# A change to a kernel

A Trainium2 kernel in raw Bass. Each change is traced through the code before it is run; then its result is given, and at the end why.

## The inputs

From the reference program:

~~~python
D_MODEL = 1024
BATCH = 1
SEQ = 256
DEPTH = 2
N_MIXERS = 2
SB_HEADS = 16
SB_HEAD_DIM = D_MODEL // SB_HEADS
SB_BLOCK = 128
RET_HEADS = 4
RET_QK_DIM = D_MODEL // RET_HEADS
RET_V_DIM = 2 * D_MODEL // RET_HEADS
RET_CHUNK = 128
ROPE_BASE = 10000.0
MLP_HIDDEN = 4 * D_MODEL
RMS_EPS = 1e-6
GN_EPS = 1e-6
N_SB_LAYERS = (DEPTH + N_MIXERS - 1) // N_MIXERS
N_RET_LAYERS = DEPTH // N_MIXERS
F32 = jnp.float32
N_A_LAYERS = DEPTH // 2
N_B_LAYERS = DEPTH - N_A_LAYERS
EPS = 1e-6
NEG_INF = -1e30
ROPE_THETA = 10000.0
GLA_HEADS = 4
GLA_DK = D_MODEL // (2 * GLA_HEADS)
GLA_DV = D_MODEL // GLA_HEADS
GLA_GATE_RANK = 16
GLA_TAU = 16.0
GLA_CHUNK = 64
GLA_IN = 2 * GLA_HEADS * GLA_DK + 2 * GLA_HEADS * GLA_DV + GLA_GATE_RANK
NSA_HEADS = 16
NSA_KV_HEADS = 4
NSA_GROUP = NSA_HEADS // NSA_KV_HEADS
NSA_HEAD_DIM = D_MODEL // NSA_HEADS
CMP_BLOCK = 32
CMP_STRIDE = 16
CMP_HIDDEN = 4 * NSA_HEAD_DIM
SEL_BLOCK = 64
SEL_TOPK = 16
WINDOW = 512
NSA_QCHUNK = 32
FFN_DIM = 2816
def setup_inputs(seed=0):
    out = dict(first_inputs(seed))
    for name, value in second_inputs(seed + 1).items():
        if name != "x":
            out[name + "_2"] = value
    return out
def setup_inputs(seed=0):
    import zlib
    import numpy as np
    out = dict(_drawn_inputs(seed))
    spreads = {}
    factors = {'norm_ffn_2': 3.129,
     'gla_norm_2': 4.837,
     'kv_norm_2': 8.0,
     'cmp_pe_k_2': 64.0,
     'cmp_pe_v_2': 64.0,
     'ffn_conv_b_2': 3.095,
     'norm_final_2': 8.678}
    for name, (base, spread) in spreads.items():
        noise = np.random.default_rng([zlib.crc32(name.encode()), seed]).standard_normal(out[name].shape)
        drawn = base * np.exp(spread * noise) if base else spread * noise
        out[name] = __import__('jax').numpy.asarray(drawn.astype(out[name].dtype))
    for name, factor in factors.items():
        out[name] = (out[name] * factor).astype(out[name].dtype)
    return out
~~~

## The kernel

This version passes the check below. Parts that the changes do not touch are left out, as marked.

~~~python
import numpy as np
import concourse.bass as bass
from concourse import mybir
F32 = mybir.dt.float32
F32R = mybir.dt.float32r
I32 = mybir.dt.int32
ALU = mybir.AluOpType
ACT = mybir.ActivationFunctionType
AX = mybir.AxisListType
T = 256
D = 1024
P = 128
TT = T // P
KT = D // P
PIECE = 2048
RING = 3
EPS = 1e-6
NEG = -1e30
SB_HEADS, RET_HEADS, GLA_HEADS, NSA_HEADS, NSA_KV = 16, 4, 4, 16, 4
# ... lines 20 to 22 left out
CMP = 16
# ... lines 24 to 32 left out
S_ID = S_ALPHA + 512
S_TOTAL = S_ID + P
N_LOW = KT * 16
N_GATE = KT * 48
N_TOTAL = N_LOW + N_GATE + 80
TAB = 1100
# ... lines 39 to 41 left out
C_RCOS, C_RSIN, C_SWAP, C_CAUSAL = 0, T, 2 * T, 2 * T + P
C_CADD = C_CAUSAL + 384
C_CMUL = C_CADD + TT * CMP
C_BD = C_CMUL + TT * CMP
# ... lines 46 to 51 left out
G_NSA = 161
G_END = 212
ARENA = 17408
def build(nc, ws, small, narrow, tables, decay, rows, x_in, out):
    from contextlib import ExitStack
    ctx = ExitStack()
    with ctx:
        def sb(name, shape, dt=F32):
            return ctx.enter_context(nc.sbuf_tensor(name, shape, dt))
        def sem(name):
            return ctx.enter_context(nc.semaphore(name))
# ... lines 63 to 65 left out
        x_hi, x_lo = sb("x_hi", [P, KT, T], F32R), sb("x_lo", [P, KT, T], F32R)
        y_hi, y_lo = sb("y_hi", [P, 12, T], F32R), sb("y_lo", [P, 12, T], F32R)
        n_hi, n_lo = sb("n_hi", [P, N_TOTAL], F32R), sb("n_lo", [P, N_TOTAL], F32R)
        sm = sb("sm", [P, S_TOTAL])
        tab = sb("tab", [P, TAB])
# ... lines 71 to 74 left out
        ps = ctx.enter_context(nc.psum_tensor("ps", [P, 8, 512], F32))
        ident = sm[:, S_ID:S_ID + P]
# ... lines 77 to 80 left out
        def region(at, *dims):
            n = int(np.prod(dims))
            assert at + n <= ARENA, (at, n)
            v = arena[:, at:at + n]
            if len(dims) == 2:
                v = v.rearrange("p (a b) -> p a b", b=dims[1])
            if len(dims) == 3:
                v = v.rearrange("p (a b c) -> p a b c", b=dims[1], c=dims[2])
            return v
# ... lines 90 to 96 left out
        rt_q, rt_k = region(0, KT, T), region(2048, KT, T)
        rt_v, rt_g = region(4096, TT, 2 * D), region(8192, TT, 2 * D)
        rt_s = region(12288, RET_HEADS, 384)
        rt_c, rt_n = region(13824, 2, 512), region(14848, 2, 512)
        rt_decay = region(15872, DECAY)
        gl_q, gl_k = region(0, 4, T), region(1024, 4, T)
        gl_v, gl_r = region(2048, TT, D), region(4096, TT, D)
        gl_c, gl_x, gl_l = region(6144, 4, T), region(7168, 4, T), region(8192, 4, T)
        gl_w = [region(9216 + 1024 * j, 4, T) for j in range(8)]
        gl_a = [region(8192, 4, P), region(8192 + 512, 4, P)]
        gl_across = gl_x[:, 0:2, :].rearrange("p a (b c) -> p (a b) c", c=P)
        gl_low = gl_l[0:16, 0, :]
        ns_raw = region(2048, 2, NSA_KV, T)
        ns_x = region(4096, 2, 16, 60)
        ns_t2 = region(4096, 2, T)
# ... lines 112 to 118 stand in the diff
        ns_f = region(7216, 2, 2, 2)
        ns_cm, ns_cl = region(7232, TT, 16), region(7264, TT, 16)
        ns_vbd = region(7296, 2, 8, 64)
# ... lines 122 to 130 stand in the diff
        ns_xl = y_lo[:, 0:8, :].rearrange("p a t -> p (a t)")[:, 0:1920].rearrange("p (i l n) -> p i l n", i=2, n=60)
        ns_xhf, ns_xlf = (y[:, 0:8, :].rearrange("p a t -> p (a t)") for y in (y_hi, y_lo))
        loaded = sem("small_loaded")
        x_loaded = [sem(f"x_loaded{t}") for t in range(TT)]
        half_done = sem("first_token_tile_done")
        tab_in, row_in = sem("tables_loaded"), sem("row_loaded")
        weights_in = [sem(f"weights_in{s}") for s in range(RING)]
        hi_ready, lo_ready = sem("piece_hi"), sem("piece_lo")
        done = sem("piece_done")
        n_ready = sem("narrow_split")
        ss_ready, ms_ready, rstd_ready = sem("sumsq_ready"), sem("meansq_ready"), sem("rstd_ready")
        xs_ready, xt_done = sem("xs_ready"), sem("norm_transposed")
        xT_hi, xT_lo = sem("xT_hi"), sem("xT_lo")
        h_ready = sem("h_ready")
        pow_ready = sem("power_ready")
        act_step, dve_step = sem("act_step"), sem("dve_step")
        stored = sem("stored")
        class Evac:
            def __init__(self, name):
                self.freed = sem(name + "_unit_freed")
        def bank(u):
            return 4 + u % 3
# ... lines 153 to 183 left out
        sb_u, rt_u, gl_u, ns_u = Evac("sb"), Evac("ret"), Evac("gla"), Evac("nsa")
        sbz, sbc, sbe, sbl, sbm = sem("sb_z"), sem("sb_clipped"), sem("sb_exp"), sem("sb_log"), sem("sb_softplus")
        sbs, sbt, sbx, sba, sbo, sbv = (sem("sb_masked"), sem("sb_summed"), sem("sb_weights"), sem("sb_wmasked"),
                                        sem("sb_out"), sem("sb_out_copied"))
        mlp_s = [(sem(f"mlp{i}_freed"), sem(f"mlp{i}_hidden"), sem(f"mlp{i}_hi"), sem(f"mlp{i}_square")) for i in range(2)]
        y_h = sem("sb_out_hi")
        ffn_s = [(sem(f"ffn{i}_freed"), sem(f"ffn{i}_hidden"), sem(f"ffn{i}_base"), sem(f"ffn{i}_tap"),
                  sem(f"ffn{i}_silu"), sem(f"ffn{i}_product"), sem(f"ffn{i}_hi")) for i in range(2)]
        rt_qk, rt_sc, rt_dec, rt_o, rt_of, rt_ms, rt_rs, rt_yr, rt_tr, rt_ya, rt_yd = (
            sem("ret_qk"), sem("ret_scores"), sem("ret_decayed"), sem("ret_o"), sem("ret_o_free"),
            sem("ret_var"), sem("ret_rstd"), sem("ret_y"), sem("ret_transposed"), sem("ret_yT_hi"), sem("ret_yT_lo"))
        gl_pj, gl_x_r, gl_e, gl_lg, gl_df, gl_ex, gl_wr, gl_lv, gl_cp, gl_o, gl_s, gl_m, gl_p, gl_yr, gl_tr, gl_ya, gl_yd, gl_rg = (
            sem("gla_small_proj"), sem("gla_logit"), sem("gla_exp"), sem("gla_log"), sem("gla_diff"), sem("gla_decay"),
# ... lines 197 to 202 stand in the diff
            sem("nsa_tanh"), sem("nsa_gelu"), sem("nsa_cmp_kv"), sem("nsa_kc"), sem("nsa_vbd"), sem("nsa_roped"))
        ns_kdr, ns_cq, ns_ci, ns_ce, ns_cpr, ns_ct, ns_cc = (
            sem("nsa_kd"), sem("nsa_cmp_scores"), sem("nsa_cmp_shifted"), sem("nsa_cmp_exp"), sem("nsa_cmp_p"),
            sem("nsa_cmp_pT"), sem("nsa_cmp_pT_copied"))
        ns_qk, ns_add, ns_mx, ns_ex, ns_co, ns_pr, ns_tp, ns_tc, ns_o, ns_oc, ns_ot, ns_oa, ns_od = (
            sem("nsa_scores"), sem("nsa_masked"), sem("nsa_max"), sem("nsa_exp"), sem("nsa_coef"), sem("nsa_p"),
            sem("nsa_pT"), sem("nsa_pT_copied"), sem("nsa_o"), sem("nsa_o_copied"), sem("nsa_oT"),
            sem("nsa_oT_hi"), sem("nsa_oT_lo"))
        block = ctx.enter_context(nc.Block())
        @block.sync
        def _(sp):
            for t in range(TT):
                sp.dma_start(h[:, t, :], x_in[t * P:(t + 1) * P, :]).then_inc(x_loaded[t], 16)
            def stream(g, turn=None):
                if turn is not None or g >= RING:
                    sp.wait_ge(lo_ready, plus(g - RING + 1, turn, RING))
                src = ws[g] if turn is None else ws[bass.ds(turn * RING + g, 1), :, :].rearrange("a p n -> p (a n)")
                sp.dma_start(ring[:, g % RING, :], src).then_inc(weights_in[g % RING], 16)
# ... lines 221 to 231 left out
            sp.wait_ge(stored, 16 * TT)
        @block.gpsimd
        def _(pool):
            gp = nc.gpsimd
            gp.memset(power[:, :], -0.5).then_inc(pow_ready, 1)
            pool.wait_ge(pow_ready, 1)
            def norm_power(n):
                for t in range(TT):
                    pool.wait_ge(ms_ready, 2 * n + t + 1)
                    gp.tensor_tensor(rstd[:, t:t + 1], msq[:, t:t + 1], power[:, 0:1], ALU.pow).then_inc(rstd_ready, 1)
# ... lines 242 to 259 left out
            for u in range(8):
                dst = rt_q if u < 4 else rt_k
# ... lines 262 to 265 left out
                gp.tensor_tensor(v[:, 1, :], b[:, 0:T], a[:, T:2 * T], ALU.add).then_inc(rt_qk, 1)
            pool.wait_ge(rt_ms, 1)
            gp.tensor_tensor(rs8, ms8, power[:, 0:8], ALU.pow).then_inc(rt_rs, 1)
# ... lines 269 to 272 left out
            for t in range(TT):
                pool.wait_ge(gl_sl, t + 1)
                gp.tensor_tensor(gl_r[:, t, :], gl_r[:, t, :], rowg[:, :], ALU.mult).then_inc(gl_rg, 1)
            pool.wait_ge(gl_m, 1)
            gp.tensor_tensor(rs8, ms8, power[:, 0:8], ALU.pow).then_inc(gl_p, 1)
            norm_power(6)
            def ffn(n):
                freed, ready, base, tap, sl, pr, hh = ffn_s[n]
                st = ffn_h[n]
                def up(c, turn):
                    for u in (2 * c, 2 * c + 1):
                        pool.wait_ge(sl, plus(u + 1, turn, 6))
                        gp.tensor_tensor(prod[:, u % 2, :], silu[:, u % 2, :], conv[:, u % 2, 1, :], ALU.mult)\
                          .then_inc(pr, 1)
                        pool.wait_ge(hh, plus(u + 1, turn, 6))
                        i = 4 * (c % 3) + u % 2
                        gp.tensor_tensor(y_lo[:, i, :], prod[:, u % 2, :], y_hi[:, i, :].bitcast(F32), ALU.subtract)\
                          .then_inc(ready, 1)
# ... lines 291 to 296 stand in the diff
                    v = ns_s[:, it % 3, :, P * t:P * t + P * (t + 1)]
                    f = ns_f[:, it % 2, :, t:t + 1].broadcast_to([P, 2, P * (t + 1)])
                    r = gp.tensor_tensor(v, v, f, ALU.mult)
                r.then_inc(ns_pr, 1)
            norm_power(8)
            ffn(1)
            norm_power(9)
        @block.tensor
        def _(pe):
            mm = nc.tensor.matmul
            def norm(n):
                for t in range(TT):
# ... lines 309 to 315 left out
            def x_tiles(n, k):
                if k % 2 == 0:
                    pe.wait_ge(xT_lo, 4 * XT_OF[n] + k // 2 + 1)
            def split(g, turn=None, each=0):
                pe.wait_ge(lo_ready, plus(g + 1, turn, each))
            def mm3(o, lh, ll, rh, rl, start, stop):
                mm(o, lh, rh, start=start, stop=False, skip_group_check=True)
                mm(o, lh, rl, start=False, stop=False, skip_group_check=True)
                return mm(o, ll, rh, start=False, stop=stop, skip_group_check=True)
            def transposed(g, u, freed, first=None, turn=None, each=0, units=0):
                split(g, turn, each)
                if u >= 3:
                    pe.wait_ge(freed, plus(u - 2, turn, units))
                s = g % RING
                for j in range(2):
                    for k in range(KT):
                        if first is not None and j == 0:
                            x_tiles(first, k)
                        c = k * 256 + j * P
                        r = mm3(ps[:, bank(u), j * T:(j + 1) * T], w_hi[:, s, c:c + P], w_lo[:, s, c:c + P],
                                x_hi[:, k, :], x_lo[:, k, :], k == 0, k == KT - 1)
                r.then_inc(done, 1)
# ... lines 338 to 385 left out
            def sb_z_(p):
                if p == 0:
                    pe.wait_ge(tab_in, 16)
# ... lines 389 to 391 left out
                for i in range(2):
                    b, o = 4 + 2 * (p % 2) + i, 64 * i
                    mm(ps[:, b, 0:T], sb_k[o:o + 64, p, 0:P], sb_q[o:o + 64, p, :], start=True, stop=True,
                       skip_group_check=True)
                    r = mm(ps[:, b, T:384], sb_k[o:o + 64, p, P:T], sb_q[o:o + 64, p, P:T], start=False, stop=True,
                           skip_group_check=True)
# ... lines 398 to 521 left out
            for u in range(4):
                transposed(G_NSA + u, u, ns_u.freed, first=7 if u == 0 else None)
            natural(G_NSA + 4, 4, ns_u.freed)
            pe.wait_ge(ns_u.freed, 6)
            norm("7b")
            pe.wait_ge(ns_xr, 2)
            for i in range(2):
                for e in range(2):
                    g = G_NSA + 6 + 2 * i + e
                    split(g)
                    s = g % RING
                    for l in range(8):
                        w, x = l * 256, (16 * i + 8 * e + l) * 60
# ... lines 535 to 595 stand in the diff
                    pe.wait_ge(ns_kdr, 2)
                    pe.wait_ge(ns_qrr, 4)
                else:
                    pe.wait_ge(ns_add, it)
                for i in range(2):
                    o = 64 * i
                    kd = ns_kd[o:o + 64, br, pr // 2, :]
                    q = ns_qr[o:o + 64, pr, :]
                    mm(ps[:, 4 + i, 0:P], q[:, 0:P], kd[:, 0:P], start=True, stop=True)
                    r = mm(ps[:, 4 + i, P:384], q[:, P:T], kd, start=True, stop=True)
                r.then_inc(ns_qk, 1)
            def ns_t_(it):
                pe.wait_ge(ns_pr, it + 1)
                for i in range(2):
                    for j in range(3):
                        r = nc.tensor.transpose(ps[:, 6 + i, j * P:(j + 1) * P],
                                                ns_s[:, it % 3, i, j * P:(j + 1) * P], ident)
                r.then_inc(ns_tp, 1)
            def ns_pv_(it):
                br, pr = it // 8, it % 8
                pe.wait_ge(ns_tc, it + 1)
                for i in range(2):
                    hd = 2 * pr + i
# ... lines 619 to 627 stand in the diff
                return r
            ns_qk_(0)
            ns_qk_(1)
            for it in range(16):
                if it + 2 < 16:
# ... lines 633 to 639 stand in the diff
                transpose_pair(4 + g, ns_on, g).then_inc(ns_ot, 1)
            for i in range(4):
                pe.wait_ge(ns_od, i + 1)
                accumulate(G_NSA + 14 + i, (2 * i, 2 * i + 1), i == 0, i == 3)
            norm(8)
            hidden(8, ffn_h[1], ffn_s[1][0], ffn_s[1][1])
        @block.scalar
        def _(act):
            A = nc.scalar.activation
# ... lines 649 to 651 left out
            act.dma_start(tab[:, :], tables[0]).then_inc(tab_in, 16)
            act.dma_start(rowg[:, :], rows[0:1, :].partition_broadcast(P)).then_inc(row_in, 16)
            def link(ins):
                steps[0] += 1
                ins.then_inc(act_step, 1)
                act.wait_ge(act_step, steps[0])
            def sumsq(n):
                for t in range(TT):
# ... lines 660 to 663 left out
                    A(xs[:, t, :], h[:, t, :], ACT.Square, accum_out=ssq[:, t:t + 1]).then_inc(ss_ready, 1)
            def hi(g, turn=None, each=0):
                s = g % RING
                act.wait_ge(weights_in[s], 16 * (g // RING + 1) + (0 if turn is None else turn * (16 * each // RING)))
                A(w_hi[:, s, :], ring[:, s, :], ACT.Copy).then_inc(hi_ready, 1)
            def refill(g, turn=None, each=0):
                if g + RING < G_END:
                    act.wait_ge(done, plus(g + 1, turn, each))
                    hi(g + RING, turn, each)
# ... lines 673 to 684 left out
            def evac(u, g, dst, freed, func=ACT.Copy, scale=1.0, after=None):
                if after is not None:
                    act.wait_ge(freed, after)
                act.wait_ge(done, g + 1)
                A(dst, ps[:, bank(u), :], func, scale=scale).then_inc(freed, 1)
            def mlp(n):
                freed, ready, hh, sq = mlp_s[n]
                st = mlp_h[n]
                def up(c, turn):
                    for u in (2 * c, 2 * c + 1):
# ... lines 695 to 698 left out
                        A(relu[:, u % 2, :], ps[:, bank(u), :], ACT.Relu).then_inc(freed, 1)
# ... lines 700 to 708 left out
            def ffn(n):
                freed, ready, base, tap, sl, pr, hh = ffn_s[n]
# ... lines 711 to 715 left out
                def up(c, turn):
                    for u in (2 * c, 2 * c + 1):
# ... lines 718 to 721 left out
                        for e in range(2):
                            r = A(conv[:, u % 2, e, :], ps[:, bank(u), e * T:(e + 1) * T], ACT.Identity,
                                  scale=par(u, 4 + e, turn), bias=par(u, 6 + e, turn))
# ... lines 725 to 727 left out
                        A(silu[:, u % 2, :], conv[:, u % 2, 0, :], ACT.Silu).then_inc(sl, 1)
                        act.wait_ge(pr, plus(u + 1, turn, 6))
                        A(y_hi[:, 4 * (c % 3) + u % 2, :], prod[:, u % 2, :], ACT.Copy).then_inc(hh, 1)
# ... lines 731 to 740 left out
            A(n_hi[:, :], narrow_raw, ACT.Copy).then_inc(n_ready, 1)
            for u in range(8):
                if u == 4:
                    act.wait_ge(n_ready, 2)
                evac(u, G_SB + u, (sb_q if u < 4 else sb_k)[:, 2 * (u % 4):2 * (u % 4) + 2, :], sb_u.freed,
                     scale=0.125 if u < 4 else 1.0)
# ... lines 747 to 752 left out
            def sb_soft(p):
                e = sb_e[:, p % 2, :, :]
                act.wait_ge(sbc, p + 1)
                A(e, e, ACT.Exp).then_inc(sbe, 1)
                act.wait_ge(sbe, p + 1)
                A(e, e, ACT.Ln, bias=1.0).then_inc(sbl, 1)
            def sb_hi(p):
                act.wait_ge(sbo, p + 1)
                A(y_hi[:, p, :], ps[:, p % 2, 0:T], ACT.Copy).then_inc(y_h, 1)
            sb_soft(0)
            sb_soft(1)
            for p in range(8):
                act.wait_ge(sbt, p + 1)
                b = 4 + 2 * (p % 2)
                A(sb_a[:, p % 2, :, :], ps[:, b:b + 2, 0:384], ACT.Exp).then_inc(sbx, 1)
# ... lines 768 to 776 left out
            act.dma_start(tab[:, :], tables[1]).then_inc(tab_in, 16)
            act.dma_start(rt_decay, decay).then_inc(tab_in, 16)
# ... lines 779 to 790 left out
            for i in range(8):
                v = rt_g[:, i % 2, (i // 2) * 512:(i // 2 + 1) * 512]
                act.wait_ge(rt_of, i + 1)
                A(v, v, ACT.Copy, scale=rs8[:, i:i + 1]).then_inc(rt_yr, 1)
# ... lines 795 to 806 left out
            act.dma_start(tab[:, :], tables[2]).then_inc(tab_in, 16)
# ... lines 808 to 814 left out
            for u in range(1, 5):
                dst = (gl_q if u < 3 else gl_k)[:, 2 * ((u - 1) % 2):2 * ((u - 1) % 2) + 2, :]
# ... lines 817 to 819 left out
            A(gl_l[:, :, :], gl_l[:, :, :], ACT.Exp).then_inc(gl_e, 1)
            act.wait_ge(gl_e, 1)
            A(gl_l[:, :, :], gl_l[:, :, :], ACT.Ln, bias=1.0).then_inc(gl_lg, 1)
            for j in range(8):
# ... lines 824 to 826 left out
                A(w, w, ACT.Exp, scale=-1.0 / 16.0).then_inc(gl_ex, 1)
# ... lines 828 to 833 left out
            for t in range(TT):
                act.wait_ge(gl_u.freed, 15)
                A(gl_r[:, t, :], gl_r[:, t, :], ACT.Silu).then_inc(gl_sl, 1)
# ... lines 837 to 843 left out
            for g in range(4):
                act.wait_ge(gl_tr, g + 1)
                A(y_hi[:, 2 * g:2 * g + 2, :], ps[:, g, :].rearrange("p (a t) -> p a t", t=T), ACT.Copy).then_inc(gl_ya, 1)
# ... lines 847 to 850 left out
            act.dma_start(tab[:, :], tables[3]).then_inc(tab_in, 16)
# ... lines 852 to 855 left out
            for u in range(2):
                act.wait_ge(done, G_NSA + u + 1)
                for o in range(2):
                    src = ps[64 * o:64 * o + 64, bank(u), :].rearrange("p (a t) -> p a t", t=T)
                    A(ns_raw[0:64, u, o:o + 3:2, :], src, ACT.Copy)
                    r = A(ns_raw[64:128, u, o:o + 3:2, 0:T - 1], src[:, :, 1:T], ACT.Copy)
                r.then_inc(ns_u.freed, 1)
                refill(G_NSA + u)
            for u in range(2, 4):
                evac(u, G_NSA + u, ns_k[:, u - 2, :, :], ns_u.freed)
                refill(G_NSA + u)
            refill(G_NSA + 4)
            for t in range(TT):
                evac(4 + t, G_NSA + 5, ns_v[:, t, :], ns_u.freed)
            for i in range(2):
                act.wait_ge(ns_xf, i + 1)
                A(ns_xh[:, i, :, :], ns_x[:, i, :, :], ACT.Copy).then_inc(ns_xhr, 1)
            refill(G_NSA + 5)
            norm_tiles("7b")
            for i in range(2):
                refill(G_NSA + 6 + 2 * i)
# ... lines 877 to 886 stand in the diff
                        A(ns_h[:, i, :, 0:60], x, ACT.Square).then_inc(ns_sq, 1)
# ... lines 888 to 905 stand in the diff
                    for t in range(2):
                        v = ns_s[:, it % 3, i, P * t:P * t + P * (t + 1)]
                        r = A(v, v, ACT.Exp, bias=ns_m[:, it % 2, i, t:t + 1], accum_out=ns_l[:, it % 2, i, t:t + 1])
                r.then_inc(ns_ex, 1)
            def ns_copy(it):
                act.wait_ge(ns_tp, it + 1)
                A(ns_p[:, it % 2, :, :], ps[:, 6:8, 0:384], ACT.Copy).then_inc(ns_tc, 1)
            ns_exp(0)
# ... lines 914 to 921 stand in the diff
                A(y_hi[:, 2 * g:2 * g + 2, :], ps[:, 4 + g, :].rearrange("p (a t) -> p a t", t=T), ACT.Copy)\
                    .then_inc(ns_oa, 1)
            for i in range(3):
                refill(G_NSA + 14 + i)
            norm(8, G_NSA + 17)
            ffn(1)
            sumsq(9)
        @block.vector
        def _(dve):
            V = nc.vector
            steps, residuals = [0], [0]
            def link(ins):
                steps[0] += 1
                ins.then_inc(dve_step, 1)
                dve.wait_ge(dve_step, steps[0])
            def mean_square(n, t):
                dve.wait_ge(ss_ready, 2 * n + t + 1)
                V.tensor_scalar(msq[:, t:t + 1], ssq[:, t:t + 1], 1.0 / D, EPS, ALU.mult, ALU.add).then_inc(ms_ready, 1)
            def lo(g, turn=None, each=0):
                s = g % RING
                dve.wait_ge(hi_ready, plus(g + 1, turn, each))
                V.tensor_tensor(w_lo[:, s, :], ring[:, s, :], w_hi[:, s, :].bitcast(F32), ALU.subtract).then_inc(lo_ready, 1)
            def refill(g, turn=None, each=0):
                if g + RING < G_END:
                    lo(g + RING, turn, each)
# ... lines 947 to 955 left out
            def scaled(n):
                for t in range(TT):
# ... lines 958 to 960 left out
                    V.tensor_scalar(xs[:, t, :], h[:, t, :], rstd[:, t:t + 1], None, ALU.mult).then_inc(xs_ready, 1)
# ... lines 962 to 966 left out
            def y_pair(i, b, ready):
                V.tensor_tensor(y_lo[:, i:i + 2, :], ps[:, b, :].rearrange("p (a t) -> p a t", t=T),
                                y_hi[:, i:i + 2, :].bitcast(F32), ALU.subtract).then_inc(ready, 1)
            def natural_norm(n, row, dst, ready):
                dve.wait_ge(row_in, 16 * (row + 1))
                for t in range(TT):
# ... lines 973 to 975 left out
                    V.scalar_tensor_tensor(dst[:, t, :], h[:, t, :], rstd[:, t:t + 1], rowg[:, :],
                                           ALU.mult, ALU.mult).then_inc(ready, 1)
            def residual(n, g):
                for j in range(4):
# ... lines 980 to 986 left out
                    V.tensor_tensor(v, ps[:, j, :], v, ALU.add).then_inc(h_ready, 1)
            def mlp(n):
                freed, ready, hh, sq = mlp_s[n]
                st = mlp_h[n]
                def up(c, turn):
                    for u in (2 * c, 2 * c + 1):
                        dve.wait_ge(freed, plus(u + 1, turn, 6))
                        v = relu[:, u % 2, :]
                        V.tensor_tensor(square[:, u % 2, :], v, v, ALU.mult).then_inc(sq, 1)
# ... lines 996 to 998 left out
                        V.tensor_tensor(y_lo[:, i:i + 2, :], square[:, u % 2, :].rearrange("p (a t) -> p a t", t=T),
                                        y_hi[:, i:i + 2, :].bitcast(F32), ALU.subtract).then_inc(ready, 1)
# ... lines 1001 to 1006 left out
            def ffn(n):
                freed, ready, base, tap, sl, pr, hh = ffn_s[n]
# ... lines 1009 to 1013 left out
                def up(c, turn):
                    for u in (2 * c, 2 * c + 1):
                        dve.wait_ge(base, plus(u + 1, turn, 6))
                        for e in range(2):
                            v = conv[:, u % 2, e, 1:T]
                            V.scalar_tensor_tensor(v, ps[:, bank(u), e * T:(e + 1) * T - 1], par(u, 2 + e, turn), v,
                                                   ALU.mult, ALU.add).then_inc(tap, 1)
# ... lines 1021 to 1040 left out
            V.tensor_tensor(n_lo[:, :], narrow_raw, n_hi[:, :].bitcast(F32), ALU.subtract).then_inc(n_ready, 1)
# ... lines 1042 to 1050 left out
            def out_copy(p):
                dve.wait_ge(y_h, p + 1)
                V.tensor_tensor(y_lo[:, p, :], ps[:, p % 2, 0:T], y_hi[:, p, :].bitcast(F32), ALU.subtract).then_inc(sbv, 1)
# ... lines 1054 to 1073 left out
            dve.wait_ge(tab_in, 48)
            cos = tab[:, C_COS:C_COS + T].unsqueeze(1).broadcast_to([P, 2, T])
            sin = tab[:, C_SIN:C_SIN + T].unsqueeze(1).broadcast_to([P, 2, T])
            for u in range(8):
# ... lines 1078 to 1080 left out
                src = ps[:, bank(u), :].rearrange("p (a t) -> p a t", t=T)
# ... lines 1082 to 1087 left out
            for hd in range(RET_HEADS):
                dve.wait_ge(rt_sc, hd + 1)
                c = 384 * hd
                V.tensor_tensor(rt_s[:, hd, :], ps[:, 4 + hd, 0:384], rt_decay[:, c:c + 384], ALU.mult).then_inc(rt_dec, 1)
            for i in range(8):
# ... lines 1093 to 1096 left out
                V.scalar_tensor_tensor(v, ps[:, i % 4, :], mv[:, i, 0:1], v, ALU.subtract, ALU.mult).then_inc(rt_of, 1)
            V.tensor_scalar(ms8, mv[:, :, 1], EPS, None, ALU.add).then_inc(rt_ms, 1)
# ... lines 1099 to 1139 left out
            for j in range(8):
                n = 2 << j
                c = flat.rearrange("p (b n) -> p b n", n=n)
                V.tensor_tensor(level(gl_w[j], j), c, c[:, :, n // 2 - 1:n // 2].broadcast_to([P, 4 * T // n, n]),
                                ALU.subtract).then_inc(gl_df, 1)
                if j == 3:
                    refill(G_GLA + 4)
            for j in range(8):
# ... lines 1148 to 1151 left out
                V.tensor_tensor(w[:, :, n // 2:n], w[:, :, n // 2:n], level(gl_q, j)[:, :, n // 2:n],
                                ALU.mult).then_inc(gl_wr, 1)
                if j < 7:
                    refill(G_GLA + 5 + j)
            dve.wait_ge(tab_in, 64)
# ... lines 1157 to 1167 left out
            V.tensor_scalar(ms8, ss8, 1.0 / 256, EPS, ALU.mult, ALU.add).then_inc(gl_m, 1)
# ... lines 1169 to 1187 left out
            dve.wait_ge(tab_in, 80)
            for g in range(4):
                refill(G_NSA + g)
            for i in range(2):
                dve.wait_ge(ns_u.freed, i + 1)
                for l in range(16):
                    o = ns_x[:, i, l, :].rearrange("p (a n) -> p a n", n=15)
                    pe_ = sm[:, S_PE + 16 * i + l:S_PE + 16 * i + l + 1]
                    r = V.tensor_scalar(o, ns_raw[:, i, :, 2 * l:2 * l + 16 * 14 + 1:16], pe_, None, ALU.add)
                r.then_inc(ns_xf, 1)
            refill(G_NSA + 4)
            for i in range(2):
                dve.wait_ge(ns_xhr, i + 1)
                V.tensor_tensor(ns_xl[:, i, :, :], ns_x[:, i, :, :], ns_xh[:, i, :, :].bitcast(F32), ALU.subtract)\
# ... lines 1202 to 1209 stand in the diff
                dve.wait_ge(ns_sq, i + 1)
                link(V.tensor_scalar(a, a, 0.044715, 1.0, ALU.mult, ALU.add))
                V.tensor_tensor(a, x, a, ALU.mult).then_inc(ns_u1, 1)
            for i in range(2):
                dve.wait_ge(ns_th, i + 1)
                o = ns_h[:, 2 + i, :, :].rearrange("p c (a n) -> p c a n", n=CMP)
                for c in range(2):
                    r = V.scalar_tensor_tensor(o[:, c, :, 0:15], ns_h[:, i, c, 0:60].rearrange("p (a n) -> p a n", n=15),
                                               1.0, ps[:, i, 256 + c * 64:256 + c * 64 + 60].rearrange("p (a n) -> p a n", n=15),
                                               ALU.add, ALU.mult)
                r.then_inc(ns_hr, 1)
            dve.wait_ge(ns_hr, 2)
            for g in range(2):
                for c in range(2):
                    src = ns_h[:, 3, c, :].rearrange("p (a n) -> p a n", n=CMP)[:, 2 * g:2 * g + 2, :]
# ... lines 1225 to 1280 stand in the diff
                    dve.wait_ge(ns_tp, it - 2)
                s = ns_s[:, it % 3, :, :]
                V.tensor_tensor(s, ps[:, 4:6, 0:384],
                                tab[:, C_CAUSAL:C_CAUSAL + 384].unsqueeze(1).broadcast_to([P, 2, 384]), ALU.add)\
                 .then_inc(ns_add, 1)
                dve.wait_ge(ns_add, it + 1)
                for t in range(2):
                    r = V.tensor_reduce(ns_m[:, it % 2, :, t], s[:, :, P * t:P * t + P * (t + 1)], AX.X, ALU.max,
                                        negate=True)
                r.then_inc(ns_mx, 1)
            def ns_coef(it):
                dve.wait_ge(ns_ex, it + 1)
                l, f = ns_l[:, it % 2, :, :], ns_f[:, it % 2, :, :]
                link(V.reciprocal(f, l))
                br, pr = it // 8, it % 8
                g = ns_gate[:, :, 16 * (br + 1) + 2 * pr:16 * (br + 1) + 2 * pr + 2].rearrange("p t h -> p h t")
                V.tensor_tensor(f, f, g, ALU.mult).then_inc(ns_co, 1)
            ns_scores(0)
            ns_coef(0)
            ns_scores(1)
            for it in range(16):
                if it + 2 < 16:
# ... lines 1303 to 1308 stand in the diff
            for g in range(4):
                dve.wait_ge(ns_oa, g + 1)
                y_pair(2 * g, 4 + g, ns_od)
            for i in range(2):
                refill(G_NSA + 14 + i)
            residual(8, G_NSA + 17)
            norm(8, G_NSA + 16, G_NSA + 17)
# ... lines 1316 to 1330 left out
    for hd in range(RET_HEADS):
# ... lines 1332 to 1443 left out
~~~

## The check

Each version is built for the chip and then run in the instruction-level simulator with its race detector on. The run must end, and the outputs must be finite and agree with the reference within bounds. A version can fail by a data race, a semaphore race, a deadlock, NaN or inf, wrong values, a read of memory that it has not written, or a refusal by the build. The simulator fills memory that was never written with NaN and refuses most reads of bytes that still belong to an earlier tile.

## Change 1, to the kernel above

~~~diff
--- before.py
+++ after.py
@@ -112,7 +112,7 @@
         ns_s = region(4096, 3 * 2, 384).rearrange("p (s i) n -> p s i n", i=2)
         ns_h = region(6016, 4, 2, 64)
         ns_hv = region(6528, 2, 2, P)
-        ns_kc = region(7040, NSA_KV, CMP)
+        ns_kc = region(3072, NSA_KV, 2 * CMP)
         ns_gate = region(7104, TT, 48)
         ns_m = region(7200, 2, 2, 2)
         ns_l = region(7208, 2, 2, 2)
@@ -122,9 +122,9 @@
         ns_kd = region(8320, 2, NSA_KV, T)
         ns_v = region(10368, TT, 512)
         ns_q, ns_qr = region(11392, KT, T), region(13440, KT, T)
-        ns_k, ns_t1 = region(15488, 2, 2, T), region(16512, 2, T)
+        ns_k, ns_t1 = region(15488, 2, 2, T), region(4608, 2, 2, T)
         ns_p = region(15488, 2, 2, 384)
-        ns_cs, ns_cp = region(15488, TT, 16, CMP), region(16000, 4, P)
+        ns_cs, ns_cp = region(2048, TT, 16, CMP), region(2560, 4, P)
         ns_on = region(2048, TT, D)
         ns_pre, ns_gt = region(7296, 2, T), region(7808, T)
         ns_xh = y_hi[:, 0:8, :].rearrange("p a t -> p (a t)")[:, 0:1920].rearrange("p (i l n) -> p i l n", i=2, n=60)
@@ -197,6 +197,7 @@
             sem("gla_w"), sem("gla_level"), sem("gla_level_copied"), sem("gla_o"), sem("gla_sumsq"), sem("gla_meansq"),
             sem("gla_rstd"), sem("gla_y"), sem("gla_transposed"), sem("gla_yT_hi"), sem("gla_yT_lo"), sem("gla_gate"))
         gl_sl, ns_xf, ns_xhr = sem("gla_silu"), sem("nsa_blocks_f32"), sem("nsa_blocks_hi")
+        ns_cos = sem("nsa_cos_product")
         ns_prr, ns_gtr = sem("nsa_inner_hidden"), sem("nsa_gates_transposed")
         ns_pj, ns_xr, ns_hd, ns_sq, ns_u1, ns_th, ns_hr, ns_kv, ns_kcr, ns_vr, ns_qrr = (
             sem("nsa_small_proj"), sem("nsa_blocks"), sem("nsa_hidden"), sem("nsa_square"), sem("nsa_inner"),
@@ -291,6 +292,14 @@
                 st.run(pool, up, lambda c, turn: None)
             ffn(0)
             norm_power(7)
+            pool.wait_ge(tab_in, 80)
+            pool.wait_ge(ns_xr, 2)
+            rcos = tab[:, C_RCOS:C_RCOS + T].unsqueeze(1).broadcast_to([P, 2, T])
+            for i in range(6):
+                pool.wait_ge(ns_u.freed, 4 if i < 2 else 8 + i)
+                dst, raw = (ns_t1[:, i, :, :], ns_k[:, i, :, :]) if i < 2 else \
+                    (ns_qr[:, 2 * (i - 2):2 * (i - 2) + 2, :], ns_q[:, 2 * (i - 2):2 * (i - 2) + 2, :])
+                gp.tensor_tensor(dst, raw, rcos, ALU.mult).then_inc(ns_cos, 1)
             for it in range(16):
                 pool.wait_ge(ns_co, it + 1)
                 for t in range(2):
@@ -535,61 +544,69 @@
                         r = mm3(ps[:, i, 0:256], ns_xhf[:, x:x + P], ns_xlf[:, x:x + P],
                                 w_hi[:, s, w:w + 256], w_lo[:, s, w:w + 256], e + l == 0, e * l == 7)
                     r.then_inc(done, 1)
-            for u in range(6, 10):
-                transposed(G_NSA + 4 + u, u, ns_u.freed, first="7b" if u == 6 else None)
-                if u == 6:
+            pe.wait_ge(tab_in, 80)
+            swap = tab[:, C_SWAP:C_SWAP + P]
+            def ns_swap(u, src):
+                pe.wait_ge(ns_u.freed, u - 2)
+                mm(ps[:, bank(u), :], swap, src, start=True, stop=True).then_inc(ns_pj, 1)
+            for i in range(2):
+                ns_swap(6 + i, ns_k[:, i, :, :])
+            pe.wait_ge(ns_u.freed, 6)
+            for k in range(KT):
+                x_tiles("7b", k)
+                c = N_LOW + 48 * k
+                r = mm3(ps[:, bank(8), 0:T], n_hi[:, c:c + P], n_lo[:, c:c + P], x_hi[:, k, :], x_lo[:, k, :],
+                        k == 0, k == KT - 1)
+            r.then_inc(ns_pj, 1)
+            for u in range(9, 13):
+                transposed(G_NSA + 1 + u, u, ns_u.freed)
+                if u == 9:
+                    pe.wait_ge(ns_gtr, 1)
+                    for t in range(TT):
+                        r = nc.tensor.transpose(ps[:, bank(8), T + t * 64:T + t * 64 + 48],
+                                                ns_gt[0:48, t * P:(t + 1) * P], ident[0:48, 0:48])
+                    r.then_inc(ns_pj, 1)
                     for i in range(2):
                         pe.wait_ge(ns_prr, i + 1)
                         for c in range(2):
                             r = nc.tensor.transpose(ps[:, i, 256 + c * 64:256 + c * 64 + 60],
                                                     ns_pre[0:60, i, c * P:(c + 1) * P], ident[0:60, 0:60])
                         r.then_inc(ns_hd, 1)
-            pe.wait_ge(tab_in, 80)
-            swap = tab[:, C_SWAP:C_SWAP + P]
-            for i in range(6):
-                pe.wait_ge(ns_u.freed, 10 if i < 3 else 10 + i - 2)
-                src = ns_k[:, i, :, :] if i < 2 else ns_q[:, 2 * (i - 2):2 * (i - 2) + 2, :]
-                mm(ps[:, bank(10 + i), :], swap, src, start=True, stop=True).then_inc(ns_pj, 1)
-            pe.wait_ge(ns_u.freed, 14)
-            for k in range(KT):
-                c = N_LOW + 48 * k
-                r = mm3(ps[:, bank(16), 0:T], n_hi[:, c:c + P], n_lo[:, c:c + P], x_hi[:, k, :], x_lo[:, k, :],
-                        k == 0, k == KT - 1)
-            r.then_inc(ns_pj, 1)
-            pe.wait_ge(ns_gtr, 1)
-            for t in range(TT):
-                r = nc.tensor.transpose(ps[:, bank(16), T + t * 64:T + t * 64 + 48], ns_gt[0:48, t * P:(t + 1) * P],
-                                        ident[0:48, 0:48])
-            r.then_inc(ns_pj, 1)
             pe.wait_ge(ns_hr, 2)
             for c in range(2):
                 r = mm(ps[:, 2, 0:64], sm[:, S_W2K + c * P:S_W2K + (c + 1) * P], ns_h[:, 2, c, :],
                        start=c == 0, stop=c == 1)
             r.then_inc(ns_kv, 1)
+            for i in range(2):
+                ns_swap(13 + i, ns_q[:, 2 * i:2 * i + 2, :])
             pe.wait_ge(ns_hr, 3)
             for g in range(2):
                 for c in range(2):
                     r = mm(ps[:, 3, g * 64:(g + 1) * 64], ns_hv[:, g, c, :],
                            sm[:, S_W2V + c * 64:S_W2V + (c + 1) * 64], start=c == 0, stop=c == 1)
             r.then_inc(ns_kv, 1)
+            for i in range(2, 4):
+                ns_swap(13 + i, ns_q[:, 2 * i:2 * i + 2, :])
             pe.wait_ge(ns_kcr, 1)
-            pe.wait_ge(ns_u.freed, 17)
             for t in range(TT):
-                for hd in range(NSA_HEADS):
-                    o = 64 * (hd % 2)
-                    c = t * P + hd // 2 * CMP
-                    r = mm(ps[:, 6 - hd % 2, c:c + CMP], ns_q[o:o + 64, hd // 2, t * P:(t + 1) * P],
-                           ns_kc[o:o + 64, hd // 4, :], start=True, stop=True)
+                for pr in range(NSA_HEADS // 2):
+                    c = t * T + pr * 2 * CMP
+                    r = mm(ps[:, 7, c:c + 2 * CMP], ns_q[:, pr, t * P:(t + 1) * P], ns_kc[:, pr // 2, :],
+                           start=True, stop=True)
             r.then_inc(ns_cq, 1)
-            pe.wait_ge(ns_cpr, 1)
-            for i in range(4):
-                r = nc.tensor.transpose(ps[:, 7, i * P:(i + 1) * P],
-                                        ns_cs[:, i // 2, 8 * (i % 2):8 * (i % 2) + 8, :], ident)
-            r.then_inc(ns_ct, 1)
-            pe.wait_ge(ns_cc, 1)
-            pe.wait_ge(ns_vr, 2)
-            for i in range(4):
-                mm(ps[:, i, :], ns_cp[:, i, :], ns_vbd[:, i % 2, :, :], start=True, stop=False, skip_group_check=True)
+            def ns_cmp_t():
+                pe.wait_ge(ns_cpr, 1)
+                pe.wait_ge(ns_tc, 8)
+                for i in range(4):
+                    r = nc.tensor.transpose(ps[:, 7, i * P:(i + 1) * P],
+                                            ns_cs[:, i // 2, 8 * (i % 2):8 * (i % 2) + 8, :], ident)
+                r.then_inc(ns_ct, 1)
+                pe.wait_ge(ns_cc, 1)
+            def ns_cmp_v():
+                pe.wait_ge(ns_vr, 2)
+                for i in range(4):
+                    mm(ps[:, i, :], ns_cp[:, i, :], ns_vbd[:, i % 2, :, :], start=False, stop=False,
+                       skip_group_check=True)
             def ns_qk_(it):
                 br, pr = it // 8, it % 8
                 if it == 0:
@@ -619,9 +636,9 @@
                     v = ns_v[:, :, br * 256 + (hd // 4) * 64:br * 256 + (hd // 4) * 64 + 64]
                     c = (hd % 8) * 64
                     p_ = ns_p[:, it % 2, i, :]
-                    mm(ps[:, hd // 8, c:c + 64], p_[:, 0:P], v[:, 0, :], start=False, stop=br == 1,
+                    mm(ps[:, hd // 8, c:c + 64], p_[:, 0:P], v[:, 0, :], start=br == 0, stop=br == 1,
                        skip_group_check=True)
-                    mm(ps[:, 2 + hd // 8, c:c + 64], p_[:, P:T], v[:, 0, :], start=False, stop=False,
+                    mm(ps[:, 2 + hd // 8, c:c + 64], p_[:, P:T], v[:, 0, :], start=br == 0, stop=False,
                        skip_group_check=True)
                     r = mm(ps[:, 2 + hd // 8, c:c + 64], p_[:, T:384], v[:, 1, :], start=False, stop=br == 1,
                            skip_group_check=True)
@@ -633,7 +650,11 @@
                     ns_qk_(it + 2)
                 if it:
                     ns_pv_(it - 1)
+                if it == 8:
+                    ns_cmp_t()
                 ns_t_(it)
+                if it == 8:
+                    ns_cmp_v()
             ns_pv_(15).then_inc(ns_o, 1)
             pe.wait_ge(ns_oc, 4)
             for g in range(4):
@@ -877,10 +898,16 @@
                 act.wait_ge(done, G_NSA + 8 + 2 * i)
                 A(ns_pre[0:60, i, :], ps[0:60, i, 0:256], ACT.Copy).then_inc(ns_prr, 1)
                 refill(G_NSA + 7 + 2 * i)
-            for u in range(6, 10):
-                evac(u, G_NSA + 4 + u, ns_q[:, 2 * (u - 6):2 * (u - 6) + 2, :], ns_u.freed, scale=0.125)
-                refill(G_NSA + 4 + u)
-                if u == 6:
+            act.wait_ge(ns_pj, 3)
+            A(ns_gt[0:48, :], ps[0:48, bank(8), 0:T], ACT.Sigmoid).then_inc(ns_gtr, 1)
+            act.wait_ge(ns_u.freed, 8)
+            act.wait_ge(ns_pj, 4)
+            A(ns_gate[:, :, :], ps[:, bank(8), T:T + 128].rearrange("p (t n) -> p t n", n=64)[:, :, 0:48],
+              ACT.Copy).then_inc(ns_u.freed, 1)
+            for u in range(9, 13):
+                evac(u, G_NSA + 1 + u, ns_q[:, 2 * (u - 9):2 * (u - 9) + 2, :], ns_u.freed, scale=0.125)
+                refill(G_NSA + 1 + u)
+                if u == 9:
                     for i in range(2):
                         act.wait_ge(ns_hd, i + 1)
                         x = ps[:, i, 256:384].rearrange("p (c n) -> p c n", n=64)[:, :, 0:60]
@@ -888,18 +915,11 @@
                     for i in range(2):
                         act.wait_ge(ns_u1, i + 1)
                         A(ns_h[:, i, :, 0:60], ns_h[:, i, :, 0:60], ACT.Tanh, scale=0.7978845608028654).then_inc(ns_th, 1)
-            act.wait_ge(ns_u.freed, 16)
-            act.wait_ge(ns_pj, 7)
-            A(ns_gt[0:48, :], ps[0:48, bank(16), 0:T], ACT.Sigmoid).then_inc(ns_gtr, 1)
-            act.wait_ge(ns_pj, 8)
-            A(ns_gate[:, :, :], ps[:, bank(16), T:T + 128].rearrange("p (t n) -> p t n", n=64)[:, :, 0:48],
-              ACT.Copy).then_inc(ns_u.freed, 1)
             act.wait_ge(ns_kv, 1)
-            A(ns_kc[:, :, :], ps[:, 2, 0:64], ACT.Copy, scale=0.5).then_inc(ns_kcr, 1)
-            act.wait_ge(ns_ci, 1)
-            A(ns_cs[:, :, :, :], ns_cs[:, :, :, :], ACT.Exp).then_inc(ns_ce, 1)
-            act.wait_ge(ns_ct, 1)
-            A(ns_cp[:, :, :], ps[:, 7, :], ACT.Copy).then_inc(ns_cc, 1)
+            for o in range(2):
+                r = A(ns_kc[64 * o:64 * o + 64, :, CMP * o:CMP * o + CMP],
+                      ps[64 * o:64 * o + 64, 2, 0:64].rearrange("p (a n) -> p a n", n=CMP), ACT.Copy, scale=0.5)
+            r.then_inc(ns_kcr, 1)
             def ns_exp(it):
                 act.wait_ge(ns_mx, it + 1)
                 for i in range(2):
@@ -914,8 +934,14 @@
             for it in range(16):
                 if it:
                     ns_copy(it - 1)
+                if it == 8:
+                    act.wait_ge(ns_ct, 1)
+                    A(ns_cp[:, :, :], ps[:, 7, :], ACT.Copy).then_inc(ns_cc, 1)
                 if it + 1 < 16:
                     ns_exp(it + 1)
+                if it == 2:
+                    act.wait_ge(ns_ci, 1)
+                    A(ns_cs[:, :, :, :], ns_cs[:, :, :, :], ACT.Exp).then_inc(ns_ce, 1)
             ns_copy(15)
             for g in range(4):
                 act.wait_ge(ns_ot, g + 1)
@@ -1202,8 +1228,24 @@
                  .then_inc(ns_xr, 1)
             refill(G_NSA + 5)
             norm_tiles("7b")
-            for g in range(6, 11):
+            link(V.memset(ns_kc[:, :, :], 0.0))
+            for g in range(6, 10):
                 refill(G_NSA + g)
+            rsin = tab[:, C_RSIN:C_RSIN + T].unsqueeze(1).broadcast_to([P, 2, T])
+            for i in range(2):
+                dve.wait_ge(ns_pj, i + 1)
+                dve.wait_ge(ns_u.freed, 6 + i)
+                V.tensor_tensor(ns_t2[:, :, :], ps[:, bank(6 + i), :].rearrange("p (a t) -> p a t", t=T), rsin,
+                                ALU.mult).then_inc(ns_u.freed, 1)
+                dve.wait_ge(ns_u.freed, 7 + i)
+                dve.wait_ge(ns_cos, i + 1)
+                for o in range(2):
+                    for d in range(2):
+                        r = V.tensor_tensor(ns_kd[64 * d:64 * d + 64, i, o:o + 3:2, :],
+                                            ns_t1[64 * o:64 * o + 64, i, :, :], ns_t2[64 * o:64 * o + 64, :, :], ALU.add)
+                r.then_inc(ns_kdr, 1)
+                dve.wait_ge(ns_kdr, i + 1)
+            refill(G_NSA + 10)
             for i in range(2):
                 x = ps[:, i, 256:384].rearrange("p (c n) -> p c n", n=64)[:, :, 0:60]
                 a = ns_h[:, i, :, 0:60]
@@ -1225,56 +1267,45 @@
                     dst = ns_hv[:, g, c, :].rearrange("p (a b n) -> p a b n", b=4, n=CMP)
                     r = V.tensor_copy(dst, src.unsqueeze(2).broadcast_to([P, 2, 4, CMP]))
             r.then_inc(ns_hr, 1)
-            rcos = tab[:, C_RCOS:C_RCOS + T].unsqueeze(1).broadcast_to([P, 2, T])
-            rsin = tab[:, C_RSIN:C_RSIN + T].unsqueeze(1).broadcast_to([P, 2, T])
             for g in range(11, 14):
                 refill(G_NSA + g)
-            dve.wait_ge(ns_u.freed, 10)
-            for i in range(6):
-                raw = ns_k[:, i, :, :] if i < 2 else ns_q[:, 2 * (i - 2):2 * (i - 2) + 2, :]
-                link(V.tensor_tensor(ns_t1[:, :, :], raw, rcos, ALU.mult))
-                dve.wait_ge(ns_pj, i + 1)
-                V.tensor_tensor(ns_t2[:, :, :], ps[:, bank(10 + i), :].rearrange("p (a t) -> p a t", t=T), rsin,
+            for i in range(4):
+                dve.wait_ge(ns_pj, 5 + i)
+                dve.wait_ge(ns_u.freed, 13 + i)
+                V.tensor_tensor(ns_t2[:, :, :], ps[:, bank(13 + i), :].rearrange("p (a t) -> p a t", t=T), rsin,
                                 ALU.mult).then_inc(ns_u.freed, 1)
-                dve.wait_ge(ns_u.freed, 11 + i)
-                if i < 2:
-                    for o in range(2):
-                        for d in range(2):
-                            r = V.tensor_tensor(ns_kd[64 * d:64 * d + 64, i, o:o + 3:2, :],
-                                                ns_t1[64 * o:64 * o + 64, :, :], ns_t2[64 * o:64 * o + 64, :, :], ALU.add)
-                    r.then_inc(ns_kdr, 1)
-                    dve.wait_ge(ns_kdr, i + 1)
-                else:
-                    V.tensor_tensor(ns_qr[:, 2 * (i - 2):2 * (i - 2) + 2, :], ns_t1[:, :, :], ns_t2[:, :, :],
-                                    ALU.add).then_inc(ns_qrr, 1)
-                    dve.wait_ge(ns_qrr, i - 1)
-            dve.wait_ge(ns_kv, 2)
-            for g in range(2):
-                V.tensor_tensor(ns_vbd[:, g, :, :], ps[:, 3, g * 64:(g + 1) * 64].unsqueeze(1).broadcast_to([P, 8, 64]),
-                                tab[:, C_BD:C_BD + 8].unsqueeze(2).broadcast_to([P, 8, 64]), ALU.mult).then_inc(ns_vr, 1)
-            dve.wait_ge(ns_cq, 1)
+                dve.wait_ge(ns_u.freed, 14 + i)
+                dve.wait_ge(ns_cos, 3 + i)
+                v = ns_qr[:, 2 * i:2 * i + 2, :]
+                V.tensor_tensor(v, v, ns_t2[:, :, :], ALU.add).then_inc(ns_qrr, 1)
+                dve.wait_ge(ns_qrr, i + 1)
             c3 = ns_cs[:, :, :, :].rearrange("p t h n -> p (t h) n")
-            def cmask(c, t):
-                return tab[:, c + t * CMP:c + (t + 1) * CMP].unsqueeze(1)
-            for t in range(TT):
-                for o in range(2):
-                    r = V.tensor_tensor(ns_cs[:, t, o:16:2, :],
-                                        ps[:, 6 - o, t * P:(t + 1) * P].rearrange("p (h n) -> p h n", n=CMP),
-                                        cmask(C_CADD, t).broadcast_to([P, 8, CMP]), ALU.add)
-            link(r)
             cm = ns_cm[:, :, :].rearrange("p t h -> p (t h)")
             cl = ns_cl[:, :, :].rearrange("p t h -> p (t h)")
-            link(V.tensor_reduce(cm, c3, AX.X, ALU.max))
-            V.tensor_tensor(c3, c3, cm.unsqueeze(2).broadcast_to([P, 32, CMP]), ALU.subtract).then_inc(ns_ci, 1)
-            dve.wait_ge(ns_ce, 1)
-            link(V.tensor_reduce(cl, c3, AX.X, ALU.add))
-            link(V.reciprocal(cl, cl))
-            link(V.tensor_tensor(ns_cl[:, :, :], ns_cl[:, :, :], ns_gate[:, :, 0:16], ALU.mult))
+            def cmask(c, t):
+                return tab[:, c + t * CMP:c + (t + 1) * CMP].unsqueeze(1).broadcast_to([P, 16, CMP])
+            dve.wait_ge(ns_cq, 1)
             for t in range(TT):
-                r = V.tensor_tensor(ns_cs[:, t, :, :], ns_cs[:, t, :, :], cmask(C_CMUL, t).broadcast_to([P, 16, CMP]),
-                                    ALU.mult)
+                r = V.tensor_tensor(ns_cs[:, t, :, :], ps[:, 7, t * T:(t + 1) * T].rearrange("p (h n) -> p h n", n=CMP),
+                                    cmask(C_CADD, t), ALU.add)
             link(r)
-            V.tensor_tensor(c3, c3, cl.unsqueeze(2).broadcast_to([P, 32, CMP]), ALU.mult).then_inc(ns_cpr, 1)
+            def ns_cmp_shift():
+                link(V.tensor_reduce(cm, c3, AX.X, ALU.max))
+                V.tensor_tensor(c3, c3, cm.unsqueeze(2).broadcast_to([P, 32, CMP]), ALU.subtract).then_inc(ns_ci, 1)
+            def ns_cmp_p():
+                dve.wait_ge(ns_ce, 1)
+                link(V.tensor_reduce(cl, c3, AX.X, ALU.add))
+                link(V.reciprocal(cl, cl))
+                link(V.tensor_tensor(ns_cl[:, :, :], ns_cl[:, :, :], ns_gate[:, :, 0:16], ALU.mult))
+                for t in range(TT):
+                    r = V.tensor_tensor(ns_cs[:, t, :, :], ns_cs[:, t, :, :], cmask(C_CMUL, t), ALU.mult)
+                link(r)
+                V.tensor_tensor(c3, c3, cl.unsqueeze(2).broadcast_to([P, 32, CMP]), ALU.mult).then_inc(ns_cpr, 1)
+                dve.wait_ge(ns_kv, 2)
+                for g in range(2):
+                    V.tensor_tensor(ns_vbd[:, g, :, :],
+                                    ps[:, 3, g * 64:(g + 1) * 64].unsqueeze(1).broadcast_to([P, 8, 64]),
+                                    tab[:, C_BD:C_BD + 8].unsqueeze(2).broadcast_to([P, 8, 64]), ALU.mult).then_inc(ns_vr, 1)
             def ns_scores(it):
                 dve.wait_ge(ns_qk, it + 1)
                 if it >= 3:
@@ -1303,6 +1334,10 @@
                     ns_scores(it + 2)
                 if it + 1 < 16:
                     ns_coef(it + 1)
+                if it == 1:
+                    ns_cmp_shift()
+                if it == 4:
+                    ns_cmp_p()
             dve.wait_ge(ns_o, 1)
             for j in range(4):
                 V.tensor_copy(ns_on[:, j // 2, (j % 2) * 512:(j % 2 + 1) * 512], ps[:, j, :]).then_inc(ns_oc, 1)
~~~

### Trace

1. The hunks in order.
 - Regions: `ns_kc` goes to 3072 as `[4, 32]`, `ns_t1` to 4608 with two slots, `ns_cs` to 2048, `ns_cp` to 2560.
 - New semaphore `ns_cos`. GpSimd takes the six cosine products.
 - TensorE: units are renumbered to swap k 6-7, gate 8, q 9-12, swap q 13-16. Compressed scores go to bank 7 with 32-wide block-diagonal keys. `ns_cmp_t` and `ns_cmp_v` move to trip 8. `ns_pv_` gets `start=br == 0`.
 - ScalarE: gate before q, block-wise `ns_kc`, Exp of `ns_cs` at trip 2, `ns_cp` copy at trip 8.
 - VectorE: memset of `ns_kc`, k rope early, q rope added in place, `ns_cmp_shift` at trip 1, `ns_cmp_p` (with `ns_vbd`) at trip 4.

2. Space. `ns_cs` is 2048..2560, `ns_cp` 2560..3072, `ns_kc` 3072..3200, all over `ns_raw` 2048..4096. Could `ns_raw` still be live? Its only reader is VectorE, in the loop ending `r.then_inc(ns_xf, 1)`. VectorE then waits `ns_xhr`, which follows `ns_xf`, before the memset. `ns_t1` is 4608..5632 over `ns_x` 4096..6016, and GpSimd waits `ns_xr` 2, which follows both readers of `ns_x`. `ns_t2` ends at 4608. `ns_on` at 2048 is written after `ns_o`. No overlap stays live.

3. Unit counter `ns_u.freed`: ScalarE makes 1..6, VectorE 7 and 8 (it waits 6 and 7), gate 9 (ScalarE waits 8), q 10..13, VectorE 14..17 (it waits 13..16). First trip: swap unit 6 waits 4, and bank 4 was last unit 3. Middle: unit 9 waits 7, bank 4, unit 6. Last: unit 16 waits 14, bank 5, unit 13, and its q slice came with count 13. GpSimd waits 4, 4, 10, 11, 12, 13, which match k and then q. No wait is met by a different increment.

4. Could swaps 6 and 7 hit banks still being read by the "7b" norm, now that the swaps carry no `x_tiles`? The norm's banks are in left-out lines. The last compress `split(G_NSA + 9)` needs `lo(G_NSA + 9)`, which VectorE issues from `refill(G_NSA + 6)`, after `norm_tiles("7b")`. VectorE is strict FIFO by the Trainium skill's TensorE page. The printed order therefore covers VectorE's norm work.

5. `ns_pj`: swaps 1 and 2, gate 3, gate transposes 4, q swaps 5..8. ScalarE waits 3 and 4, VectorE 1, 2 and 5..8. ScalarE's gate needs freed 8 from VectorE's k rope, which needs cosine products 1 and 2, and GpSimd supplies those on freed 4. VectorE's `refill(G_NSA + 10)` follows the k rope, and ScalarE's matching `hi` follows the unit 9 evacuation. No cycle appears.

6. Compressed scores. Column `t*256 + pr*32`, last `256 + 224 + 32 = 512`: one bank. Key rows 0..63 fill columns 0..15, rows 64..127 columns 16..31, and the memset zeros the rest. The memset precedes `ns_hr` 2, hence `ns_kv` 1, hence the ScalarE writes. Head hd lands at 16·hd, as VectorE reads it. `ns_t_(0)` writes bank 7 only after `ns_pr` 1, behind `ns_coef(0)`, behind VectorE's read of bank 7. Closed.

7. Late compressed steps. VectorE trip 1 gives `ns_ci`, ScalarE trip 2 gives `ns_ce`, VectorE trip 4 gives `ns_cpr`, TensorE trip 8 uses it. At trip 8 `ns_tc` 8 precedes the bank 7 transposes, and `ns_cc` precedes `ns_t_(8)`. No deadlock.

8. Does anything protect bank 3? The compressed values are written there by `mm(ps[:, 3, g * 64:(g + 1) * 64], ...)` and now read only in `ns_cmp_p` at VectorE trip 4: `ps[:, 3, g * 64:(g + 1) * 64]`, columns 0..127. Formerly this read preceded the first write of the accumulators, through `pe.wait_ge(ns_vr, 2)`. That wait now sits in `ns_cmp_v` at trip 8.

9. Which `ns_pv_` first writes bank 3? For it = 0..3, hd is 0..7, banks 0 and 2. For it = 4, pr = 4, hd = 8 and 9: banks 1 and 3, columns 0..127, with `start=True`. `ns_pv_(4)` runs at TensorE trip 5 and waits `ns_tc` 5. That comes from `ns_copy(4)`, from `ns_tp` 5, from `ns_pr` 5, from `ns_co` 5, from `ns_coef(4)`, which VectorE issues in trip 3.

10. Could another wait at TensorE trip 5 supply the order? `ns_qk_(7)` comes first and waits `ns_add` 7, made by `ns_scores(6)` at the head of VectorE trip 4. `ns_cmp_p` stands at the end of that trip, after `ns_coef(5)`, and itself waits `ns_ce` and performs two reductions and several multiplies first. On ScalarE, `ns_copy(4)` at trip 5 follows `ns_exp(5)`, which needs only `ns_mx` 6 from VectorE trip 3. Nothing before `ns_pv_(4)` waits for the `ns_vbd` read. It is a TensorE write against a VectorE read of the same bank, partitions and columns, unordered. The Trainium skill's PSUM page calls that pairing a collision when simultaneous. If the write wins, the values are also gone.

11. Accumulation flags. In bank 0, heads 0..7 each issue `start=br == 0`, that is True. The PSUM page says such a matmul clears the written bits of the whole bank over the written quadrants. After head 7 only columns 448..511 carry bits. `ns_cmp_v` with `start=False` then overwrites columns 0..447, losing branch 0 for seven heads of each bank. This gives finite wrong values, visible only when outputs are compared.

12. Weighing. Steps 9 and 10 give an unordered pair on bank 3 in the middle of the loop, on any schedule a detector by ordering examines. Step 11 gives wrong numbers on every schedule, but only at the final comparison. The race is expected to be met first, in `ns_pv_(4)` against the `ns_vbd` product, with wrong values as second candidate.

Verdict before the run: it fails with a data race (chance of passing: 3 in 100).

### Result

The version failed with a data race.

~~~text
PsumBankConflict: PSUM bank conflict (core 0): DVE READ(ps) and the earlier PE WRITE(ps) both use PSUM bank 3, partitions 0-31, and nothing orders them: the earlier instruction is PE instruction #6742 and engine DVE is only synchronized with PE instructions through #6720.
Prior Instruction I-6133 :  PE Matmult out=[dt.float32@ps_set+1600:[[4096, 128], [1, 64]]] in=[dt.float32@arena_set+11008:[[17408, 128], [1, 64]], dt.float32@arena_set+16128:[[17408, 128], [1, 128]]] start_tensor_calc=False stop_tensor_calc=False tile_size=(128, 128) tile_position=(0, 0) 
Current Instruction I-10811 : DVE TensorTensor wait:S[nsa_cmp_kv]>=2 out=[dt.float32@arena_set+7296:[[17408, 128], [1, 512]]] in=[dt.float32@ps_set+1536:[[4096, 128], [0, 8], [1, 64]], dt.float32@tab_set+1088:[[1100, 128], [1, 8], [0, 64]]] op=AluOpType.mult  update:S[nsa_vbd]++1
~~~

## Trying a fix

Steps 9 and 10 found it: PE's write at `ps` 1600 is bank 3, column 64, head 9 of `ns_pv_(4)`; DVE's read at 1536 feeds `ns_vbd`. A wait for `ns_vr` 2 belongs before that write. Step 11's repeated `start` needs mending too.

~~~diff
--- before.py
+++ after.py
@@ -632,4 +632,6 @@
                 br, pr = it // 8, it % 8
                 pe.wait_ge(ns_tc, it + 1)
+                if it == 4:
+                    pe.wait_ge(ns_vr, 2)
                 for i in range(2):
                     hd = 2 * pr + i
@@ -637,7 +639,7 @@
                     c = (hd % 8) * 64
                     p_ = ns_p[:, it % 2, i, :]
-                    mm(ps[:, hd // 8, c:c + 64], p_[:, 0:P], v[:, 0, :], start=br == 0, stop=br == 1,
+                    mm(ps[:, hd // 8, c:c + 64], p_[:, 0:P], v[:, 0, :], start=br == 0 and hd % 8 == 0, stop=br == 1,
                        skip_group_check=True)
-                    mm(ps[:, 2 + hd // 8, c:c + 64], p_[:, P:T], v[:, 0, :], start=br == 0, stop=False,
+                    mm(ps[:, 2 + hd // 8, c:c + 64], p_[:, P:T], v[:, 0, :], start=br == 0 and hd % 8 == 0, stop=False,
                        skip_group_check=True)
                     r = mm(ps[:, 2 + hd // 8, c:c + 64], p_[:, T:384], v[:, 1, :], start=False, stop=br == 1,
~~~

Both `ns_vbd` reads end before TensorE trip 5 touches bank 3. VectorE reaches them at the end of trip 4, needing only `ns_qk` 7, `ns_ex` 6 and `ns_ce` 1, all made without TensorE trip 5, so no deadlock should arise. Only heads 0 and 8 clear bits; the other heads overwrite their own columns, and branch 1 and the compressed values add. The remaining risk is a fault in the later compressed steps or in a left-out line. Chance of passing: 88 in 100.

The patched version passed the check.

The run confirms both mends only together; the `start` edits were not tested alone, and nothing was run on a chip. The wait cures the order; the wait for `ns_vr` in `ns_cmp_v` becomes redundant. The product could also stand before `ns_scores(0)`. "needing only `ns_qk` 7, `ns_ex` 6 and `ns_ce` 1" is too narrow: `ns_tp` 4 and `ns_kv` 2 are waited for too, both made earlier.

## Why change 1 failed

The rule is the message's: two engines' accesses to one PSUM bank on the same partitions need an order. The Trainium skill's PSUM page likewise forbids them at the same time in one bank and quadrant. Before the change `pe.wait_ge(ns_vr, 2)` stood before the loop, and so before every `ns_pv_`. A chip may also be harmed, by a collision or by overwritten compressed values (not run).

The trace in hindsight. The forecast of the trace was right. Steps 8 to 10 decided it: the moved `ns_vr` wait, then `ns_pv_(4)` as the first bank 3 writer, then the chain ending in VectorE trip 3. One detail of step 10 is false: `ns_cmp_p` performs one reduction before the product, the sum, since the maximum is taken in `ns_cmp_shift`. The missing order does not turn on it.

Step 4 rested partly on left-out norm lines; the patched version passed with that order unchanged. Step 11's loss falls in `ns_cmp_v` at trip 8, which the failing run did not reach. The patched version lacks it, because `start=br == 0 and hd % 8 == 0` leaves one clear per bank; no run showed the fault by itself.

To carry over. When a PSUM read and the wait guarding it are both deferred into a pipelined loop, find the first trip that writes that bank again and trace its waits back to the read. When accumulators open in several column slices of one bank, count how many matmuls carry `start`.
